# A change to a kernel

A Trainium2 kernel in raw Bass. Each change is traced through the code before it is run; then its result is given, and at the end why.

## The inputs

From the reference program:

~~~python
D_MODEL = 1024
BATCH = 1
SEQ = 2048
DEPTH = 1
DEC_BATCH = 1
DEC_SEQ = 512
PAST_LEN = 128
N_META = 16
EPS = 1e-6
CONV_WIDTH = 3 * D_MODEL // 8
CONV_HEADS = 6
POOL_GROUPS = 4
POOL_WINDOWS = (2, 4, 8, 16)
POOL_WIDTH = 3 * D_MODEL // 8
POOL_GROUP_DIM = POOL_WIDTH // POOL_GROUPS
FOURIER_HEADS = 4
FOURIER_WIDTH = D_MODEL - CONV_WIDTH - POOL_WIDTH
FOURIER_HEAD_DIM = FOURIER_WIDTH // FOURIER_HEADS
MIX_WIDTH = CONV_WIDTH + POOL_WIDTH + FOURIER_WIDTH
IN_WIDTH = 3 * CONV_WIDTH + POOL_WIDTH + FOURIER_WIDTH
D_FF = -(-8 * D_MODEL // (3 * 256)) * 256
kernel_name = "hymba_conv_pool_fourier_encoder"
_drawn_inputs = setup_inputs
def setup_inputs(seed: int = 0) -> dict:
    key = jax.random.key(seed)
    ks = jax.random.split(key, 16)
    f32 = jnp.float32
    nrm = lambda k, shape, s: jax.random.normal(k, shape, f32) * s
    return {
        "x_prompt": nrm(ks[0], (BATCH, SEQ, D_MODEL), 1.0),
        "x_sample": nrm(ks[1], (DEC_BATCH, DEC_SEQ, D_MODEL), 1.0),
        "meta_tokens": nrm(ks[2], (N_META, D_MODEL), 1.0),
        "norm1_g": 1.0 + nrm(ks[3], (DEPTH, D_MODEL), 0.02),
        "w_in": nrm(ks[4], (DEPTH, D_MODEL, IN_WIDTH), D_MODEL ** -0.5),
        "conv_w": nrm(ks[5], (DEPTH, 3, CONV_WIDTH), 3 ** -0.5),
        "pool_w": nrm(ks[6], (DEPTH, POOL_GROUPS, POOL_GROUP_DIM, POOL_GROUP_DIM), POOL_GROUP_DIM ** -0.5),
        "pool_scale": 1.0 + nrm(ks[7], (DEPTH, POOL_WIDTH), 0.1),
        "mix_g": 1.0 + nrm(ks[8], (DEPTH, MIX_WIDTH), 0.02),
        "w_out": nrm(ks[9], (DEPTH, MIX_WIDTH, D_MODEL), MIX_WIDTH ** -0.5),
        "norm2_g": 1.0 + nrm(ks[10], (DEPTH, D_MODEL), 0.02),
        "w_gate_up": nrm(ks[11], (DEPTH, D_MODEL, 2 * D_FF), D_MODEL ** -0.5),
        "w_down": nrm(ks[12], (DEPTH, D_FF, D_MODEL), D_FF ** -0.5),
        "final_g": 1.0 + nrm(ks[13], (D_MODEL,), 0.02),
    }
def setup_inputs(seed=0):
    import zlib
    import numpy as np
    out = dict(_drawn_inputs(seed))
    spreads = {}
    factors = {'norm1_g': 2.941, 'mix_g': 3.879, 'norm2_g': 5.215, 'final_g': 2.739}
    for name, (base, spread) in spreads.items():
        noise = np.random.default_rng([zlib.crc32(name.encode()), seed]).standard_normal(out[name].shape)
        drawn = base * np.exp(spread * noise) if base else spread * noise
        out[name] = __import__('jax').numpy.asarray(drawn.astype(out[name].dtype))
    for name, factor in factors.items():
        out[name] = (out[name] * factor).astype(out[name].dtype)
    return out
~~~

## The kernel

This version passes the check below. Parts that the changes do not touch are left out, as marked.

~~~python
from contextlib import ExitStack
import numpy as np
import concourse.bass as bass
from concourse import mybir
from concourse.alu_op_type import AluOpType as ALU
ACT = mybir.ActivationFunctionType
F32 = mybir.dt.float32
F32R = mybir.dt.float32r
P = 128
D = 1024
KD = D // P
META = 16
SEQ, DEC = 2048, 512
L1, L2 = META + SEQ, META + DEC
T = 512
NT = T // P
NB1 = SEQ // T
NBLK = (SEQ + DEC) // T
CONV = 3 * D // 8
HALO = 8
GROUP = CONV // 4
FOUR = D - 2 * CONV
HD = FOUR // 4
DFF = -(-8 * D // (3 * 256)) * 256
MF = DFF // P
EPS = 1e-6
NPAN = 3 * CONV // P
KCH, NCH = 344, 3
K2 = L2 // 2
# ... lines 30 to 36 stand in the diff
HALVES = (428, 428, 424)
SEQ_AT = (0, 428, 856)
TOKEN_AT = (1704, 848, 0)
HSEQ = sum(HALVES)
GU_ITER = HF * len(HALVES)
GU_UNITS = 2 * FORMS * GU_ITER
UNIT_RING = 8
PAIRS = ((0, 4), (4, 3), (7, 3))
GROUP_OF = (0, 0, 0, 1, 1, 1, 2, 2)
# ... lines 46 to 51 left out
class Chain:
    def __init__(self, eng, sem, base=0):
        self.eng, self.sem, self.base, self.n = eng, sem, base, 0
# ... lines 55 to 58 left out
class Forms:
    T1, T3, T2, T4 = range(4)
    B11, B12, B21, B22 = range(4)
    def __init__(self, nc, ctx, name, quadrants, sums, pieces):
        self.made = [ctx.enter_context(nc.semaphore(f"{name}_{s}_waves_made")) for s in ("even", "odd")]
        self.pieces = pieces
        view = lambda a, q: a[q, :, :, :].rearrange("m p n -> (m p n)").rearrange("(c a n) -> c a n", c=pieces, n=2048)
        self.quadrant = lambda q: view(quadrants, q)
        self.sums = lambda t: view(sums, t)
# ... lines 68 to 74 left out
    def wave(self, pool, w, piece):
        T1, T3, T2, T4, q = self.T1, self.T3, self.T2, self.T4, self.quadrant
# ... lines 77 to 98 left out
    def all_made(self, eng):
        self.wait(eng, 6)
        self.wait(eng, 7)
def project(nc, c, gu, ident, half, eps, tail, tail_stored):
    W = META + T
    with ExitStack() as ctx:
        sb = lambda n, s, d=F32: ctx.enter_context(nc.sbuf_tensor(n + "_sb", s, d))
        sem = lambda n: ctx.enter_context(nc.semaphore(n))
        w_hi = sb("w_in_hi", [P, NPAN + 5, KD, P], F32R)
        w_lo = sb("w_in_lo", [P, NPAN + 5, KD, P], F32R)
# ... lines 109 to 113 left out
        junk = sb("junk", [P, D])
# ... lines 115 to 117 left out
        rstd = sb("rstd", [P, NT])
# ... lines 119 to 129 left out
        bank = ctx.enter_context(nc.psum_tensor("proj_bank", [P, 8, 512], F32))
        flat = lambda a: a.rearrange("p t n -> p (t n)")
        raw = [flat(a[:, :, :])[:, 0:D] for a in (gated, outer, zp)]
# ... lines 133 to 488 left out
        def _(pe):
# ... lines 490 to 554 left out
                        transpose(tile(r + 1, t), t)
# ... lines 556 to 561 stand in the diff
        sem = lambda n: ctx.enter_context(nc.semaphore(n))
        self.c = c
        self.w_raw = sb("w_raw", [P, RING, D])
        self.w_hi = sb("w_panel_hi", [P, RING, D], F32R)
        self.w_lo = sb("w_panel_lo", [P, RING, D], F32R)
        self.v_hi = sb("v_hi", [P, KD, T], F32R)
        self.v_lo = sb("v_lo", [P, KD, T], F32R)
        self.mx = sb("mix_raw", [P, 2, T])
        self.mix_g = sb("mix_g_cols", [P, KD])
        self.squares = sb("mix_squares", [P, 3, T])
        self.group_means = sb("group_means", [P, 3])
        self.g_landed = sem("mix_g_landed")
        self.w_landed = [sem(f"w_landed{i}") for i in range(RING)]
        self.w_hi_made, self.w_lo_made, self.w_used = sem("w_hi_made"), sem("w_lo_made"), sem("w_used")
        self.m_hi_made, self.m_lo_made = sem("m_hi_made"), sem("m_lo_made")
        self.squares_step, self.m_used = sem("squares_step"), sem("m_used")
        self.f_stored, self.f_last_stored = sem("f_stored"), sem("f_last_stored")
        self.first_raw = None
        self.first_landed = [sem(f"first_mix_landed{k}") for k in range(KD)]
# ... lines 581 to 594 left out
    def square_mix(self, pool, k):
        g, raw = GROUP_OF[k], self.raw_mix(k)
# ... lines 597 to 605 left out
    def load_panel(self, sp, n):
        sp.wait_ge(self.w_lo_made, n + 1)
        sp.dma_start(self.w_raw[:, n % RING, :], self.c["w_panels"][n % KD, :, :]).then_inc(self.w_landed[n % RING], 16)
    def split_panel_hi(self, act, n):
        s = n % RING
        act.wait_ge(self.w_landed[s], 16 * (n // RING + 1))
        act.wait_ge(self.w_used, n + 1)
        act.activation(self.w_hi[:, s, :], self.w_raw[:, s, :], ACT.Copy).then_inc(self.w_hi_made, 1)
    def split_panel_lo(self, dve, n):
        s = n % RING
# ... lines 616 to 622 stand in the diff
    assert L2 // 2 % P + 1 == EXTRA and TILES2 == PIECE and TILES1 % PIECE == 0
    SLOTS = 3
    CH = KCH
# ... lines 626 to 644 stand in the diff
        partner = feed.w_raw.rearrange("p s (a n) -> p (s a) n", n=FOUR)[:, 0:TILES, :]
        diff = [feed.squares.rearrange("p g (a n) -> p (g a) n", n=FOUR)[:, i:i + PIECE, :] for i in (0, PIECE)]
# ... lines 647 to 663 left out
        feed.first_raw = [xf_rows[:, k, :] for k in range(TILES * FOUR // T)]
# ... lines 665 to 677 left out
        def chunks(step, chunk_end, eng, after=None):
# ... lines 679 to 884 left out
        def _(pe):
# ... lines 886 to 898 left out
            def step(ch, i, ti, n):
# ... lines 900 to 903 left out
                last = ti in (TILES2 - 1, TILES - 1)
# ... lines 905 to 912 left out
            def chunk_end(ch, n):
# ... lines 914 to 929 left out
                if not is_last(ch):
                    step(ch + 1, HEAD - 1, S1[HEAD - 1], CH)
# ... lines 932 to 955 stand in the diff
        mix_landed = feed.first_landed
        sq_made = sem("mix_sq_made")
        stat_done, ms_made, rs_made = sem("stat_done"), sem("mix_ms_made"), sem("mix_rs_made")
# ... lines 959 to 968 stand in the diff
        def _(sp):
            def h_load(b, t):
                if b >= 2:
                    sp.wait_ge(h_stored, 16 * NT * (b - 1))
                    sp.wait_ge(v_made, NT * (b - 2) + t + 1)
                sp.dma_start(h[:, b % 2, t, :], c["x"][token(b) + P * t:token(b) + P * t + P, :])\
                    .then_inc(h_landed[t], 16)
            def mix_load(b, k):
                if b >= 2:
                    sp.wait_ge(m_lo_made, KD * (b - 1) + k + 3)
# ... lines 979 to 991 stand in the diff
            sp.wait_ge(m_used, KD + 2)
            sp.wait_ge(m_lo_made, KD + 2)
            sp.wait_ge(feed.f_stored, 32 * NCH)
            sp.wait_ge(feed.f_last_stored, 32)
            for b in range(NBLK):
# ... lines 997 to 1021 stand in the diff
            def group_rstd(b):
                pool.wait_ge(ms_made, b + 1)
                pool.tensor_tensor(rs_now[:, :], ms_now[:, :], half[:, 0:12], ALU.pow).then_inc(rs_made, 1)
# ... lines 1025 to 1054 left out
        def _(act):
            def square_rows(b, t):
                act.wait_ge(proj_read, 24 * b + 16 + 2 * t + 2)
                if NT * b + t:
                    act.wait_ge(squared, NT * b + t)
                if b:
                    act.wait_ge(rstd_made, NT * (b - 1) + t + 1)
                act.activation(junk[:, :], h[:, b % 2, t, :], ACT.Square, scale=D ** -0.5, accum_out=msq[:, t:t + 1])\
                    .then_inc(squared, 1)
# ... lines 1064 to 1069 stand in the diff
                    act.activation(vt[:, 4 * g:4 * g + 4, P * t:P * t + P],
                                   bank[:, BANKS[j], :].rearrange("p (k n) -> p k n", k=4), ACT.Copy).then_inc(vt_made, 1)
            def mix_hi(b, k):
                act.wait_ge(mix_landed[k], 16 * b + 16)
                act.wait_ge(w_used, KD * (b - 1) + k + 1 + RING)
                act.activation(v_hi[:, k, :], raw(b, k), ACT.Copy, scale=feed.mix_g[:, k:k + 1])\
                    .then_inc(feed.m_hi_made, 1)
            for b in range(NBLK):
                for q in range(KD):
                    if b and q == 6:
                        v_out(b - 1)
# ... lines 1081 to 1088 stand in the diff
        @block.vector
        def _(dve):
            def proj_add(b, g, j):
# ... lines 1092 to 1096 left out
                part = h[:, b % 2, t, 512 * n:512 * n + 512]
# ... lines 1098 to 1120 left out
            for b in range(NBLK):
# ... lines 1122 to 1125 left out
                for q in range(KD):
                    if q == LAST[0]:
                        dve.wait_ge(rs_made, b + 1)
# ... lines 1129 to 1136 stand in the diff
                        v_norm(b - 1, 2)
                        v_norm(b - 1, 3)
            for t in range(NT):
                v_norm(NBLK - 1, t)
        @block.tensor
# ... lines 1142 to 1150 stand in the diff
                    pe.wait_ge(sq_made, SQUARES * b)
# ... lines 1152 to 1168 left out
            for b in range(NBLK):
                statistics(b)
# ... lines 1171 to 1177 stand in the diff
                                pe.wait_ge(proj_read, 24 * (b - 1) + 16 + j + 1)
# ... lines 1179 to 1185 left out
                    ins.then_inc(w_used, 1)
# ... lines 1187 to 1193 stand in the diff
                        pe.wait_ge(vt_made, 8 * (b - 1) + j + 1)
# ... lines 1195 to 1201 left out
def row_ranges(pair, right):
    out, lo = [], P * pair
    for at, n, token in zip(SEQ_AT, HALVES, TOKEN_AT):
        a, b = max(lo, at), min(lo + P, at + n)
# ... lines 1206 to 1221 stand in the diff
               ((0, 1, ALU.add), (1, 1, ALU.add)),
               ((1, 1, ALU.add), (1, 0, ALU.subtract)),
# ... lines 1224 to 1228 left out
    def reads_through(g, i):
        return reads_before(g) + (i + 1) * len(UPDATES[g % FORMS])
# ... lines 1231 to 1249 stand in the diff
        a_hi = sb("act_hi", [P, SLOTS, UNIT], F32R)
# ... lines 1251 to 1262 stand in the diff
        c21_made, sr_made, right_made = sem("c21_made"), sem("right_silu_made"), sem("right_made")
# ... lines 1264 to 1266 left out
        h_landed = [sem(f"h_landed_{i}") for i in range(2)]
        acc_read = sem("acc_read")
# ... lines 1269 to 1283 stand in the diff
        def slot(u):
            return (GU_UNITS + u) % SLOTS
        def unit_landed(u):
            earlier = len(range(slot(u), GU_UNITS, SLOTS))
            return 16 * earlier + 32 * ((GU_UNITS + u) // SLOTS + 1 - earlier)
        def w_lo_by(u):
            return GU_UNITS + (u // 2 if u >= 0 else u) + 1
        def acc(g, i):
            return bank[:, ((6, 7, 0, 3), (2, 5, 1, 4))[g % 2][i], :]
        def down_weights(u):
            f, k = divmod(u % UNITS, HF)
            at = ((c["w_down_q"], dn.B11), (c["down_sums"], dn.T2), (c["down_sums"], dn.T1), (c["down_sums"], dn.T3),
# ... lines 1296 to 1311 left out
        N_TILES = 2 * sum(n for _, n in PAIRS)
        @block.sync
# ... lines 1314 to 1340 stand in the diff
                if i + 2 + tiles_before(1) > ITER - 1 and i < ITER - 2 and f == 0 and y == 0:
                    sp.wait_ge(v_lo_made, FORMS * len(HALVES))
                    h_load(0, i + 2 + tiles_before(1) - ITER)
            dn.all_made(sp)
            for u in range(ALL):
                k, v = divmod(u, UNITS)
                first, n = PAIRS[k]
# ... lines 1348 to 1365 left out
        def _(pool):
            for i in range(ITER):
                k, m = divmod(i, HF)
                n, at = HALVES[k], SEQ_AT[k]
# ... lines 1370 to 1395 left out
        @block.scalar
# ... lines 1397 to 1403 stand in the diff
                if u >= SLOTS:
                    act.wait_ge(used, u - SLOTS + 1)
                act.activation(w_hi[:, s, :], raw[:, s, :], ACT.Copy).then_inc(w_hi_made, 1)
            def v_split(k, f):
                n = HALVES[k]
# ... lines 1409 to 1423 stand in the diff
                elif f == 4:
# ... lines 1425 to 1427 left out
                    act.activation(sl[:, y, 0:n], bank[:, a_of(y), 0:n], ACT.Silu).then_inc(sl_made, 1)
# ... lines 1429 to 1431 left out
            def down_w_split(u):
                s = slot(u)
                act.wait_ge(w_landed[s], unit_landed(u))
                if u + 1 < ALL:
                    act.wait_ge(w_landed[s + 1], unit_landed(u + 1))
                act.wait_ge(used, GU_UNITS + min(u + 2, ALL) - SLOTS)
                e = s + 2 if u + 1 < ALL else s + 1
                act.activation(w_hi[:, s:e, :], raw[:, s:e, :], ACT.Copy).then_inc(w_hi_made, 1)
            def a_split(u):
                s, w = slot(u), P * PAIRS[u // UNITS][1]
                act.wait_ge(w_landed[s], unit_landed(u))
                if u >= SLOTS:
                    act.wait_ge(used, GU_UNITS + u - SLOTS + 1)
                else:
                    act.wait_ge(used, 2 * FORMS * (ITER - 1) + 4 * FREED)
                act.activation(a_hi[:, s, 0:w], a_raw[:, s, 0:w], ACT.Copy).then_inc(a_hi_made, 1)
# ... lines 1448 to 1454 stand in the diff
                n = tiles_before(k) + r * PAIRS[k][1] + i
                act.wait_ge(acc_read, reads_through(FORMS * k + 5 + r, i))
                if n:
# ... lines 1458 to 1464 stand in the diff
                w_split(2 * q)
                w_split(2 * q + 1)
            for u in range(GU_UNITS):
                w_split(u + AHEAD)
                read_out(u)
                i, f, y = place(u)
                if i == 0 and y == 0 and AT[f] + 3 < FORMS:
# ... lines 1472 to 1477 stand in the diff
                if 70 <= v < 70 + PAIRS[k][1]:
# ... lines 1479 to 1481 left out
            for i in range(PAIRS[-1][1]):
                square_rows(len(PAIRS) - 1, 1, i)
        @block.vector
# ... lines 1485 to 1491 stand in the diff
                dve.tensor_tensor(w_lo[:, s, :], raw[:, s, :], w_hi[:, s, :].bitcast(F32), ALU.subtract)\
# ... lines 1493 to 1512 stand in the diff
                if f == 1:
# ... lines 1514 to 1523 left out
            def act_sums(i):
# ... lines 1525 to 1533 left out
            def read_out(u):
# ... lines 1535 to 1548 left out
                elif f == 5:
# ... lines 1550 to 1553 left out
                    dve.wait_ge(a_stored, 16 * FORMS * i)
                    dve.tensor_tensor(left[:, y, 0:n], u2[:, y, 0:n], sl[:, y, 0:n], ALU.mult).then_inc(left_made, 1)
                    if y == 1:
                        right_half(i, 0)
                elif f == 0 and i:
                    if y == 0:
# ... lines 1560 to 1579 stand in the diff
                if f == 0:
                    dve.wait_ge(h_landed[k % 2], pieces_landed(k))
# ... lines 1582 to 1588 stand in the diff
                if n == 0:
                    dve.wait_ge(gf_landed, 16)
# ... lines 1591 to 1597 stand in the diff
                w_split(2 * q)
                w_split(2 * q + 1)
            early_sums(0)
            for u in range(GU_UNITS):
# ... lines 1602 to 1606 left out
                if i % HF == HF - 2 and i + 2 < ITER and f == 2 and y == 0:
                    early_sums(i // HF + 1)
                if y == 0 and (i + 1) % HF == 0 and i + 1 < ITER and f:
# ... lines 1610 to 1617 stand in the diff
                f, i = divmod(v, HF)
                if f and i < PAIRS[k][1]:
# ... lines 1620 to 1626 left out
            last = len(PAIRS) - 1
# ... lines 1628 to 1677 left out
def build(nc, c):
    with ExitStack() as ctx:
        ident = ctx.enter_context(nc.sbuf_tensor("ident_sb", [P, P], F32))
        half = ctx.enter_context(nc.sbuf_tensor("minus_half_sb", [P, 12], F32))
        eps = ctx.enter_context(nc.sbuf_tensor("eps_sb", [P, 1], F32))
        tail = ctx.enter_context(nc.sbuf_tensor("mix_tails_sb", [P, 6, HALO], F32))
        tail_stored = ctx.enter_context(nc.semaphore("tail_stored"))
# ... lines 1685 to 1695 stand in the diff
def constants():
    k = {"ident": np.eye(P, dtype=np.float32), "reversal": np.eye(P, dtype=np.float32)[::-1].copy(),
# ... lines 1698 to 1708 left out
    for name, length, freqs, chunks in (("table1", L1, NCH * KCH, NCH), ("table2", L2, K2, 1)):
        at, width = np.arange(1, length // 2 + 1), freqs // chunks
        full = len(at) // P * P
        out = np.zeros((chunks, full // P + 1, P, 2 * width), np.float32)
        for n in range(chunks):
            f = np.arange(1 + n * width, 1 + (n + 1) * width)
            out[n, :-1] = dft_tables(length, at[:full], f).reshape(-1, P, 2 * width)
            last = np.append(at[full:], 0)
# ... lines 1717 to 1719 left out
def kernel(x_prompt, x_sample, meta_tokens, norm1_g, w_in, conv_w, pool_w, pool_scale, mix_g, w_out, norm2_g,
# ... lines 1721 to 1751 left out
    c["gu_sums"] = nc.dram_tensor("gu_sums", [4, MF, P, UNIT], F32).ap()
    c["down_sums"] = nc.dram_tensor("down_sums", [4, HF, P, UNIT], F32).ap()
    c["h1"] = nc.dram_tensor("h1", [SEQ + DEC, D], F32).ap()
    c["vT"] = nc.dram_tensor("vT", [D, SEQ + DEC], F32).ap()
    c["act_forms"] = nc.dram_tensor("act_forms", [FORMS, HF, P, HSEQ], F32).ap()
    c["xf"] = nc.dram_tensor("xf", [L1 + L2, FOUR], F32).ap()
# ... lines 1758 to 1762 left out
~~~

## The check

Each version is built for the chip and then run in the instruction-level simulator with its race detector on. The run must end, and the outputs must be finite and agree with the reference within bounds. A version can fail by a data race, a semaphore race, a deadlock, NaN or inf, wrong values, a read of memory that it has not written, or a refusal by the build. The simulator fills memory that was never written with NaN and refuses most reads of bytes that still belong to an earlier tile.

## Change 1, to the kernel above

~~~diff
--- before.py
+++ after.py
@@ -30,7 +30,6 @@
 WINDOWS = (2, 4, 8, 16)
 RING = 4
 START = (0, 1, 2, 3)
-PANELS = NBLK * KD
 HF = MF // 2
 FORMS = 7
 UNIT = D // 2
@@ -556,6 +555,32 @@
             rounds(pe, body)
 def first_token(b):
     return T * (0 - b) + T * (NBLK - 1)
+AX, A21, A22, A11, A12 = range(5)
+TURN = (0, 4, 6, 1, 2, 3, 5)
+def v_source(k, where):
+    row, right = {A11: (0, 0), A21: (0, 1), A22: (512, 1), A12: (512, 0)}[where]
+    return row, TOKEN_AT[k] + right * HALVES[k]
+class Seam:
+    def __init__(self, nc, ctx, c, gu):
+        sem = lambda n: ctx.enter_context(nc.semaphore(n))
+        self.c, self.gu = c, gu
+        self.raw = ctx.enter_context(nc.sbuf_tensor("unit_raw_sb", [P, UNIT_RING, UNIT], F32))
+        self.v_first = ctx.enter_context(nc.sbuf_tensor("v_first_sb", [P, 2, 4, max(HALVES)], F32))
+        self.vt_stored = sem("vt_stored")
+        self.v_landed = [sem(f"v_landed{i}") for i in range(4)]
+        self.w_landed = [sem(f"unit_landed{i}") for i in range(UNIT_RING)]
+        self.loaded = KD - 2
+        self.vt_all = 16 * (NBLK - 1 + NT)
+    def place(self, u):
+        i, r = divmod(u, 2 * FORMS)
+        return i, TURN[r // 2], r % 2
+    def weights(self, u):
+        gu, c = self.gu, self.c
+        i, f, y = self.place(u)
+        m = i % HF + HF * y
+        at = ((c["w_gu_q"], gu.B11), (c["gu_sums"], gu.T2), (c["gu_sums"], gu.T1), (c["gu_sums"], gu.T3),
+              (c["w_gu_q"], gu.B21), (c["w_gu_q"], gu.B22), (c["gu_sums"], gu.T4))[f]
+        return at[0][at[1], m, :, :]
 class Feed:
     def __init__(self, nc, ctx, c):
         sb = lambda n, s, d=F32: ctx.enter_context(nc.sbuf_tensor(n + "_sb", s, d))
@@ -616,7 +641,7 @@
         dve.wait_ge(self.w_hi_made, n + 1)
         dve.tensor_tensor(self.w_lo[:, s, :], self.w_raw[:, s, :], self.w_hi[:, s, :].bitcast(F32), ALU.subtract)\
             .then_inc(self.w_lo_made, 1)
-def fourier(nc, c, feed, tail_stored):
+def fourier(nc, c, feed, seam, tail_stored):
     EXTRA = L1 // 2 % P + 1
     TILES1, TILES2 = L1 // 2 // P + 1, L2 // 2 // P + 1
     TILES, PIECE = TILES1 + TILES2, 3
@@ -626,19 +651,22 @@
     with ExitStack() as ctx:
         sb = lambda n, s, d=F32: ctx.enter_context(nc.sbuf_tensor(n + "_sb", s, d))
         sem = lambda n: ctx.enter_context(nc.semaphore(n))
-        xf = sb("xf", [P, TILES, FOUR])
+        ring = seam.raw.rearrange("p s n -> p (s n)")
+        xf = ring[:, 0:TILES * FOUR].rearrange("p (t n) -> p t n", t=TILES)
+        odd = ring[:, TILES * FOUR:TILES * FOUR + 2 * CH].rearrange("p (m n) -> p m n", m=2)
+        TABLES = SLOTS * 2 * CH
+        spare = seam.v_first.rearrange("p a k n -> p (a k n)")
+        raw = spare[:, 0:TABLES].rearrange("p (s a n) -> p s a n", s=SLOTS, a=2)
+        fwd = spare[:, TABLES:TABLES + 2 * CH].rearrange("p (m n) -> p m n", m=2)
         x_hi = sb("xf_folded_hi", [P, 2, TILES, FOUR], F32R)
         x_lo = sb("xf_folded_lo", [P, 2, TILES, FOUR], F32R)
         heads = sb("head_tables", [P, 2, P])
         b_hi = sb("head_hi", [P, 2, P], F32R)
         b_lo = sb("head_lo", [P, 2, P], F32R)
-        raw = sb("table_raw", [P, SLOTS, 2, CH])
         t_hi = sb("table_hi", [P, SLOTS, 2, CH], F32R)
         t_lo = sb("table_lo", [P, SLOTS, 2, CH], F32R)
         pq_hi = sb("pq_hi", [P, 4, CH], F32R)
         pq_lo = sb("pq_lo", [P, 4, CH], F32R)
-        odd = sb("odd_part", [P, 2, CH])
-        fwd = sb("f_forward", [P, 2, CH])
         rev = sb("f_reversed", [P, 2, CH])
         bank = ctx.enter_context(nc.psum_tensor("dft_bank", [P, 8, 512], F32))
         reversal = sb("reversal", [P, P])
@@ -932,24 +960,25 @@
                 if isinstance(ch, int) and ch == 0:
                     pe.wait_ge(xf_lo_made, 2 * PIECES)
             chunks(step, chunk_end, pe, lambda ch, i: turn_round(1) if ch == 0 and i == 0 else None)
-def outproj(nc, c, feed, ident, half, eps):
+def outproj(nc, c, gu, feed, seam, ident, half, eps):
     BANKS = (4, 5, 6, 7, 0, 1, 2, 3)
     FIRST_TURN = (*range(1, 8), 0)
     SQUARES = 13
     with ExitStack() as ctx:
         sb = lambda n, s, d=F32: ctx.enter_context(nc.sbuf_tensor(n + "_sb", s, d))
         sem = lambda n: ctx.enter_context(nc.semaphore(n))
-        h = sb("h", [P, 2, NT, D])
         stage = sb("stage", [P, NT, D])
-        vt = sb("v_turned", [P, KD, T])
-        mx2 = sb("mix_raw2", [P, KD - 2, T])
-        junk = sb("h_junk", [P, D])
+        w_hi2, w_lo2 = (sb(n, [P, KD - RING, D], F32R) for n in ("w_rest_hi", "w_rest_lo"))
         square = sb("square", [P, T])
         g2 = sb("norm2", [P, D])
         ms_now, rs_now = sb("mix_mean_sq", [P, 12]), sb("rs_now", [P, 12])
         msq, ms, rstd = sb("h_mean_sq", [P, NT]), sb("h_ms", [P, NT]), sb("h_rstd", [P, NT])
+        h = sb("h", [P, 2, NT, D])
+        mx2 = seam.raw[:, 0:KD - 2, :]
+        junk = seam.raw[:, KD - 2:KD, :].rearrange("p a n -> p (a n)")
         bank = ctx.enter_context(nc.psum_tensor("out_bank", [P, 8, 512], F32))
-        w_hi, w_lo, v_hi, v_lo, squares = feed.w_hi, feed.w_lo, feed.v_hi, feed.v_lo, feed.squares
+        v_hi, v_lo, squares = feed.v_hi, feed.v_lo, feed.squares
+        vt = feed.w_raw.rearrange("p s (a n) -> p (s a) n", n=T)
         w_lo_made, w_used, m_lo_made, m_used = feed.w_lo_made, feed.w_used, feed.m_lo_made, feed.m_used
         g2_landed = sem("g2_landed")
         h_landed = [sem(f"h_landed{i}") for i in range(NT)]
@@ -959,10 +988,14 @@
         proj_done, proj_read = sem("proj_done"), sem("proj_read")
         squared, rstd_step, rstd_made = sem("h_squared"), sem("h_rstd_step"), sem("h_rstd_made")
         v_made, transposed, vt_made = sem("v_made"), sem("v_transposed"), sem("vt_made")
-        vt_stored, h_stored = sem("vt_stored"), sem("h_stored")
+        vt_stored, h_stored = seam.vt_stored, sem("h_stored")
         block = ctx.enter_context(nc.Block())
         def token(b):
             return SEQ - T * b
+        def panel(k):
+            first = k < RING
+            return [w[:, k - (0 if first else RING), :] for w in
+                    ((feed.w_hi, feed.w_lo) if first else (w_hi2, w_lo2))]
         def raw(b, k):
             return feed.mx[:, k, :] if k < 2 else mx2[:, k - 2, :]
         @block.sync
@@ -979,13 +1012,20 @@
                     sp.wait_ge(sq_made, SQUARES * (b - 1))
                 sp.dma_start(raw(b, k), c["mixT"][P * k:P * k + P, token(b) + META:token(b) + META + T])\
                     .then_inc(mix_landed[k], 16)
-            def panel(n):
-                if n < PANELS:
-                    feed.load_panel(sp, n)
             def vt_store(b):
                 sp.wait_ge(vt_made, 8 * b + 8)
                 sp.dma_start(c["vT"][:, token(b):token(b) + T].rearrange("(k p) n -> p k n", p=P), vt[:, :, :])\
                     .then_inc(vt_stored, 16)
+            def first_v_load(where):
+                row, at = v_source(0, where)
+                sp.dma_start(seam.v_first[:, where - A11, :, :], c["vT"][row:row + 512, at:at + HALVES[0]].rearrange("(k p) n -> p k n", p=P))\
+                    .then_inc(seam.v_landed[where - 1], 16)
+            def first_units():
+                sp.wait_ge(m_lo_made, KD * NBLK + 2)
+                sp.wait_ge(sq_made, SQUARES * (NBLK - 1))
+                gu.all_made(sp)
+                for u in range(KD - 2):
+                    sp.dma_start(mx2[:, u, :], seam.weights(u)).then_inc(seam.w_landed[u], 16)
             sp.dma_start(g2[:, :], c["norm2_rows"]).then_inc(g2_landed, 16)
             for t in range(NT):
                 h_load(0, t)
@@ -997,25 +1037,26 @@
                 if b + 1 < NBLK:
                     for k in range(KD):
                         mix_load(b + 1, k)
-                for q in (0, 1):
-                    panel(KD * b + KD + q)
                 if b + 1 < NBLK:
                     for t in range(NT):
                         h_load(b + 1, t)
-                for q in (2, 3):
-                    panel(KD * b + KD + q)
-                for q in (4, 5):
-                    panel(KD * b + KD + q)
                 if b:
                     vt_store(b - 1)
+                if b == 3:
+                    sp.wait_ge(vt_stored, 32)
+                    first_v_load(A11)
+                    first_v_load(A12)
+                if b == NBLK - 1:
+                    first_units()
                 for t in range(NT):
                     sp.wait_ge(proj_read, 24 * b + 16 + 2 * t + 2)
                     sp.dma_start(c["h1"][token(b) + P * t:token(b) + P * t + P, :], h[:, b % 2, t, :])\
                         .then_inc(h_stored, 16)
-                for q in (6, 7):
-                    panel(KD * b + KD + q)
-            vt_store(NBLK - 1)
-            sp.wait_ge(vt_stored, 16 * NBLK)
+            for t in range(NT):
+                sp.wait_ge(vt_made, 8 * (NBLK - 1) + 2 * t + 2)
+                at = token(NBLK - 1) + P * t
+                sp.dma_start(c["vT"][:, at:at + P].rearrange("(k p) n -> p k n", p=P), vt[:, :, P * t:P * t + P])\
+                    .then_inc(vt_stored, 16)
             sp.wait_ge(h_stored, 16 * NT * NBLK)
         @block.gpsimd
         def _(pool):
@@ -1064,6 +1105,8 @@
             def v_out(b):
                 if b:
                     act.wait_ge(vt_stored, 16 * b)
+                else:
+                    act.wait_ge(w_lo_made, RING + KD)
                 for j in range(8):
                     t, g = j // 2, j % 2
                     act.wait_ge(transposed, 8 * b + j + 1)
@@ -1081,8 +1124,9 @@
                     if q == 6:
                         for t in range(NT):
                             square_rows(b, t)
-                    if KD * b + q + RING < PANELS:
-                        feed.split_panel_hi(act, KD * b + q + RING)
+                    if b == 0 and q < KD - RING:
+                        act.wait_ge(feed.w_landed[q], 32)
+                        act.activation(w_hi2[:, q, :], feed.w_raw[:, q, :], ACT.Copy).then_inc(feed.w_hi_made, 1)
                     if b + 1 < NBLK:
                         mix_hi(b + 1, q)
             v_out(NBLK - 1)
@@ -1129,8 +1173,10 @@
                     if q in (2, 5, 6):
                         for j in range(8):
                             proj_add(b, GROUP_OF[q], j)
-                    if KD * b + q + RING < PANELS:
-                        feed.split_panel_lo(dve, KD * b + q + RING)
+                    if b == 0 and q < KD - RING:
+                        dve.wait_ge(feed.w_hi_made, RING + q + 1)
+                        dve.tensor_tensor(w_lo2[:, q, :], feed.w_raw[:, q, :], w_hi2[:, q, :].bitcast(F32), ALU.subtract)\
+                            .then_inc(feed.w_lo_made, 1)
                     if b + 1 < NBLK:
                         mix_lo(b + 1, q)
                     if b and q == 0:
@@ -1142,9 +1188,9 @@
         def _(pe):
             pe.wait_ge(feed.g_landed, 32)
             def product(b, k, j, first, last):
-                t, n, s = j // 2, j % 2, k % RING
+                t, n = j // 2, j % 2
                 return split_product(pe, bank[:, BANKS[j], :], [x[:, k, P * t:P * t + P] for x in (v_hi, v_lo)],
-                                     [w[:, s, 512 * n:512 * n + 512] for w in (w_hi, w_lo)], first, last)
+                                     [w[:, 512 * n:512 * n + 512] for w in panel(k)], first, last)
             def statistics(b):
                 if b:
                     pe.wait_ge(proj_read, 24 * (b - 1) + 16 + 1)
@@ -1171,7 +1217,8 @@
                 for k in range(KD - 2):
                     g = GROUP_OF[k]
                     pe.wait_ge(m_lo_made, KD * b + k + 3)
-                    pe.wait_ge(w_lo_made, KD * b + k + 1 + RING)
+                    if b == 0:
+                        pe.wait_ge(w_lo_made, k + 1 + RING)
                     for j in FIRST_TURN if k == 0 else range(8):
                         if k == 0:
                             if b:
@@ -1187,7 +1234,8 @@
                     if b and k == LAST[1]:
                         transposes(b - 1, 24 * b + 8)
                 pe.wait_ge(m_lo_made, KD * b + KD + 2)
-                pe.wait_ge(w_lo_made, KD * b + KD + RING)
+                if b == 0:
+                    pe.wait_ge(w_lo_made, KD + RING)
                 for j in range(8):
                     pe.wait_ge(proj_read, 24 * b + 8 + j + 1)
                     if b:
@@ -1206,16 +1254,14 @@
         if a < b:
             out.append((a - lo, b - lo, token + a - at + (n if right else 0)))
     return out
-def swiglu(nc, c, gu, dn, half, eps):
+def swiglu(nc, c, gu, dn, seam, half, eps):
     HM, SLOTS, AHEAD = max(HALVES), UNIT_RING, 6
     ITER, UNITS = GU_ITER, FORMS * HF
     ALL = UNITS * len(PAIRS)
-    A11, A21, A22, A12, AX = range(5)
     E_, N6, D_, S3 = range(1, 5)
     a_of, b_of, c_of = (lambda y: 3 * y), (lambda y: 3 * y + 1), (lambda y: 3 * y + 2)
     g_of = lambda y: 6 + y
     ACC = (a_of, b_of, c_of, b_of, a_of, c_of, g_of)
-    TURN = (0, 4, 6, 1, 2, 3, 5)
     AT = tuple(TURN.index(f) for f in range(FORMS))
     UPDATES = (((0, 0, ALU.add), (0, 1, ALU.subtract), (1, 0, ALU.add), (1, 1, ALU.subtract)),
                ((0, 1, ALU.add), (1, 1, ALU.add), (1, 0, ALU.subtract)),
@@ -1231,19 +1277,19 @@
     with ExitStack() as ctx:
         sb = lambda n, s, d=F32: ctx.enter_context(nc.sbuf_tensor(n + "_sb", s, d))
         sem = lambda n: ctx.enter_context(nc.semaphore(n))
-        raw = sb("gu_raw", [P, SLOTS, UNIT])
+        s1, u2, u3, sl = (sb(n, [P, 2, HM]) for n in ("s1", "u2", "u3", "silu"))
+        sb("gap_after_silu", [P, RING * D - 8 * HM])
         w_hi, w_lo = (sb(n, [P, SLOTS, UNIT], F32R) for n in ("gu_hi", "gu_lo"))
-        s1, u2, u3, sl, left, right = (sb(n, [P, 2, HM]) for n in ("s1", "u2", "u3", "silu", "act_left", "act_right"))
-        asum = sb("act_sums", [P, 3, HM])
+        left, right, asum = (sb(n, [P, m, HM]) for n, m in (("act_left", 2), ("act_right", 2), ("act_sums", 3)))
         msq, ms, rstd = (sb(n, [P, 4]) for n in ("y_mean_sq", "y_ms", "y_rstd"))
+        raw = seam.raw
+        V_FORM, RING_SIZE = FORMS * 4 * HM, SLOTS * UNIT
+        FREED = -(-RING_SIZE // (4 * HM))
         with ExitStack() as first:
             early = lambda n, s, d=F32: first.enter_context(nc.sbuf_tensor(n + "_sb", s, d))
-            vraw = early("v_raw", [P, 5, 4, HM])
             vf_hi, vf_lo = (early(n, [P, FORMS, 4, HM], F32R) for n in ("v_form_hi", "v_form_lo"))
-        V_RAW, V_FORM, RING_SIZE = 5 * 4 * HM, FORMS * 4 * HM, SLOTS * UNIT
-        h_even = sb("h_even", [P, 2, PAIRS[0][1], D])
-        sb("gap_after_v_raw", [P, V_RAW - 2 * PAIRS[0][1] * D])
-        FREED = -(-RING_SIZE // (4 * HM))
+            v_rest = early("v_rest", [P, 3, 4, HM])
+        v_part = lambda where, n: (v_rest[:, where, :, 0:n] if where < A11 else seam.v_first[:, where - A11, :, 0:n])
         a_raw = sb("act_raw", [P, SLOTS, UNIT])
         junk = sb("y_junk", [P, D])
         sb("gap_after_junk", [P, FREED * 4 * HM - RING_SIZE - D])
@@ -1251,12 +1297,21 @@
         y_tile = sb("y_tiles", [P, 2, D])
         sb("gap_after_y_tiles", [P, V_FORM - FREED * 4 * HM - RING_SIZE - 2 * D])
         a_lo = sb("act_lo", [P, SLOTS, UNIT], F32R)
-        h = (h_even, sb("h_odd", [P, 2, PAIRS[1][1], D]))
+        h_odd = sb("h_odd", [P, 2, PAIRS[1][1], D])
         gf = sb("final", [P, D])
+        sb("gap_after_final", [P, V_FORM - RING_SIZE - 2 * PAIRS[1][1] * D - D])
+        FIVE = 12 * HM // D
+        h_five = sb("h_even", [P, FIVE, D])
+        h_three = seam.v_first.rearrange("p a k n -> p (a k n)")[:, 0:3 * D].rearrange("p (t n) -> p t n", t=3)
+        def h(k, r, i):
+            if k % 2:
+                return h_odd[:, r, i, :]
+            t = PAIRS[0][1] * r + i
+            return h_five[:, t, :] if t < FIVE else h_three[:, t - FIVE, :]
         bank = ctx.enter_context(nc.psum_tensor("gu_bank", [P, 8, 512], F32))
-        w_landed = [sem(f"unit_landed{i}") for i in range(SLOTS)]
+        w_landed, v_landed, vt_stored = seam.w_landed, seam.v_landed, seam.vt_stored
         w_hi_made, w_lo_made, used = sem("gu_hi_made"), sem("gu_lo_made"), sem("gu_used")
-        v_landed, v_summed = [sem(f"v_landed{i}") for i in range(4)], sem("v_summed")
+        v_summed = sem("v_summed")
         v_hi_made, v_lo_made = sem("v_form_hi_made"), sem("v_form_lo_made")
         s1_made, u2_made, u3_made, c22_made = sem("s1_made"), sem("u2_made"), sem("u3_made"), sem("c22_made")
         sl_made, c12_made, left_made = sem("silu_made"), sem("c12_made"), sem("left_made")
@@ -1269,15 +1324,7 @@
         squared, rstd_step, rstd_made, y_made = sem("y_squared"), sem("y_rstd_step"), sem("y_rstd_made"), sem("y_made")
         y_stored = [sem(f"y_stored{i}") for i in range(2)]
         block = ctx.enter_context(nc.Block())
-        def place(u):
-            i, r = divmod(u, 2 * FORMS)
-            return i, TURN[r // 2], r % 2
-        def gu_weights(u):
-            i, f, y = place(u)
-            m = i % HF + HF * y
-            at = ((c["w_gu_q"], gu.B11), (c["gu_sums"], gu.T2), (c["gu_sums"], gu.T1), (c["gu_sums"], gu.T3),
-                  (c["w_gu_q"], gu.B21), (c["w_gu_q"], gu.B22), (c["gu_sums"], gu.T4))[f]
-            return at[0][at[1], m, :, :]
+        place, gu_weights = seam.place, seam.weights
         V_SOURCE = (A11, AX, A21, A11, A12, AX, A22)
         V_SUM = (0, N6, E_, D_, 0, S3, 0)
         V_LOAD_AT = {2: A11, 4: A12, 6: A21, 8: A22}
@@ -1314,27 +1361,25 @@
         def _(sp):
             def v_load(k, where):
                 n = HALVES[k]
-                row, at = {A11: (0, 0), A21: (0, n), A22: (512, n), A12: (512, 0)}[where]
-                sp.dma_start(vraw[:, where, :, 0:n], c["vT"][row:row + 512, TOKEN_AT[k] + at:TOKEN_AT[k] + at + n]
-                             .rearrange("(k p) n -> p k n", p=P)).then_inc(v_landed[where], 16)
+                row, at = v_source(k, where)
+                sp.dma_start(v_part(where, n), c["vT"][row:row + 512, at:at + n]
+                             .rearrange("(k p) n -> p k n", p=P)).then_inc(v_landed[where - 1], 16)
             def h_load(k, n):
                 if k >= 2:
                     sp.wait_ge(y_made, tiles_before(k - 1))
                 r, i = tile_of(k, n)
                 for p0, p1, row in row_ranges(PAIRS[k][0] + i, r):
-                    sp.dma_start(h[k % 2][p0:p1, r, i, :], c["h1"][row:row + p1 - p0, :]).then_inc(h_landed[k % 2], 16)
-            v_load(0, A11)
-            gu.all_made(sp)
+                    sp.dma_start(h(k, r, i)[p0:p1, :], c["h1"][row:row + p1 - p0, :]).then_inc(h_landed[k % 2], 16)
+            v_load(0, A22)
+            v_load(0, A21)
             for u in range(GU_UNITS):
                 if u >= SLOTS:
                     sp.wait_ge(w_lo_made, u - SLOTS + 1)
-                sp.dma_start(raw[:, u % SLOTS, :], gu_weights(u)).then_inc(w_landed[u % SLOTS], 16)
+                if u >= seam.loaded:
+                    sp.dma_start(raw[:, u % SLOTS, :], gu_weights(u)).then_inc(w_landed[u % SLOTS], 16)
                 i, f, y = place(u)
-                if u == 1:
-                    v_load(0, A12)
-                elif u == 3:
-                    v_load(0, A21)
-                    v_load(0, A22)
+                if u == 2 * FORMS:
+                    sp.wait_ge(vt_stored, seam.vt_all)
                 if i % HF in V_LOAD_AT and f == 0 and y == 0 and i // HF + 1 < len(HALVES):
                     sp.wait_ge(v_lo_made, FORMS * (i // HF + 1))
                     v_load(i // HF + 1, V_LOAD_AT[i % HF])
@@ -1397,7 +1442,8 @@
         def _(act):
             def w_split(u):
                 if u >= GU_UNITS:
-                    splits(u - GU_UNITS)
+                    if u % 2 == 0:
+                        down_w_split(u - GU_UNITS)
                     return
                 s = u % SLOTS
                 act.wait_ge(w_landed[s], 16 * (u // SLOTS + 1))
@@ -1409,15 +1455,17 @@
                 if V_SUM[f]:
                     act.wait_ge(v_summed, 4 * k + V_SUM[f])
                 else:
-                    act.wait_ge(v_landed[V_SOURCE[f]], 16 * (k + 1))
+                    act.wait_ge(v_landed[V_SOURCE[f] - 1], 16 * (k + 1))
                 if k:
                     act.wait_ge(used, 2 * FORMS * (HF * k - 1) + 2 * AT[f] + 2)
-                act.activation(vf_hi[:, AT[f], :, 0:n], vraw[:, V_SOURCE[f], :, 0:n], ACT.Copy).then_inc(v_hi_made, 1)
+                act.activation(vf_hi[:, AT[f], :, 0:n], v_part(V_SOURCE[f], n), ACT.Copy).then_inc(v_hi_made, 1)
             def read_out(u):
                 i, f, y = place(u)
                 n, past = HALVES[i // HF], 2 * (i - 1) + y + 1
                 if f == 0:
                     act.wait_ge(used, u + 1)
+                    if u == 0:
+                        act.wait_ge(vt_stored, seam.vt_all)
                     if i:
                         act.wait_ge(right_made, past)
                     act.activation(s1[:, y, 0:n], bank[:, a_of(y), 0:n], ACT.Copy).then_inc(s1_made, 1)
@@ -1448,7 +1496,7 @@
             def splits(u):
                 if u >= ALL:
                     return
-                if u % 2 == 0:
+                if u % 2 == 0 and u >= AHEAD:
                     down_w_split(u)
                 a_split(u)
             def square_rows(k, r, i):
@@ -1458,7 +1506,7 @@
                     act.wait_ge(squared, n)
                 if n >= 4:
                     act.wait_ge(rstd_made, n - 3)
-                act.activation(junk[:, :], h[k % 2][:, r, i, :], ACT.Square, scale=D ** -0.5,
+                act.activation(junk[:, :], h(k, r, i), ACT.Square, scale=D ** -0.5,
                                accum_out=msq[:, n % 4:n % 4 + 1]).then_inc(squared, 1)
             for q, f in enumerate(TURN[:3]):
                 v_split(0, f)
@@ -1472,6 +1520,8 @@
                     v_split(0, TURN[AT[f] + 3])
                 if i % HF == HF - 1 and y == 1 and i + 1 < ITER:
                     v_split(i // HF + 1, f)
+            for u in range(AHEAD):
+                a_split(u)
             for u in range(ALL):
                 k, v = divmod(u, UNITS)
                 splits(u + AHEAD)
@@ -1485,7 +1535,8 @@
         def _(dve):
             def w_split(u):
                 if u >= GU_UNITS:
-                    splits(u - GU_UNITS)
+                    if u % 2 == 0:
+                        down_w_split(u - GU_UNITS)
                     return
                 s = u % SLOTS
                 dve.wait_ge(w_hi_made, u + 1)
@@ -1493,20 +1544,20 @@
                     .then_inc(w_lo_made, 1)
             def v_sum(k, what):
                 n = HALVES[k]
-                part = lambda slot: vraw[:, slot, :, 0:n]
+                part = lambda slot: v_part(slot, n)
                 out, x, y = ((A21, A21, A22), (AX, A11, A21), (A11, A22, AX), (AX, A12, AX))[what - 1]
                 if what != E_:
                     dve.wait_ge(v_summed, 4 * k + what - 1)
                 if what in (D_, S3):
                     dve.wait_ge(v_lo_made, FORMS * k + AT[1] + 1)
                 for where in {E_: (A21, A22), N6: (A11,), D_: (), S3: (A12,)}[what]:
-                    dve.wait_ge(v_landed[where], 16 * (k + 1))
+                    dve.wait_ge(v_landed[where - 1], 16 * (k + 1))
                 dve.tensor_tensor(part(out), part(x), part(y), ALU.subtract).then_inc(v_summed, 1)
             def v_split(k, f):
                 n = HALVES[k]
                 dve.wait_ge(v_hi_made, FORMS * k + AT[f] + 1)
                 q = AT[f]
-                dve.tensor_tensor(vf_lo[:, q, :, 0:n], vraw[:, V_SOURCE[f], :, 0:n], vf_hi[:, q, :, 0:n].bitcast(F32),
+                dve.tensor_tensor(vf_lo[:, q, :, 0:n], v_part(V_SOURCE[f], n), vf_hi[:, q, :, 0:n].bitcast(F32),
                                   ALU.subtract).then_inc(v_lo_made, 1)
             def v_step(k, f):
                 v_split(k, f)
@@ -1560,20 +1611,25 @@
                         right_half(i - 1, 1)
                     else:
                         act_sums(i - 1)
-            def splits(u):
-                if u >= ALL:
-                    return
+            def down_w_split(u):
+                s = slot(u)
+                e = s + 2 if u + 1 < ALL else s + 1
+                dve.wait_ge(w_hi_made, w_lo_by(u))
+                dve.tensor_tensor(w_lo[:, s:e, :], raw[:, s:e, :], w_hi[:, s:e, :].bitcast(F32), ALU.subtract)\
+                    .then_inc(w_lo_made, 1)
+            def a_split(u):
                 s, w = slot(u), P * PAIRS[u // UNITS][1]
-                if u % 2 == 0:
-                    e = s + 2 if u + 1 < ALL else s + 1
-                    dve.wait_ge(w_hi_made, w_lo_by(u))
-                    dve.tensor_tensor(w_lo[:, s:e, :], raw[:, s:e, :], w_hi[:, s:e, :].bitcast(F32), ALU.subtract)\
-                        .then_inc(w_lo_made, 1)
                 dve.wait_ge(a_hi_made, u + 1)
                 if u == 0:
                     dve.wait_ge(used, 2 * FORMS * (ITER - 1) + 2 * FREED)
                 dve.tensor_tensor(a_lo[:, s, 0:w], a_raw[:, s, 0:w], a_hi[:, s, 0:w].bitcast(F32), ALU.subtract)\
                     .then_inc(a_lo_made, 1)
+            def splits(u):
+                if u >= ALL:
+                    return
+                if u % 2 == 0:
+                    down_w_split(u)
+                a_split(u)
             def update(k, f, i):
                 g = FORMS * k + f
                 dve.wait_ge(used, GU_UNITS + UNITS * k + HF * (f + 1))
@@ -1582,7 +1638,7 @@
                 else:
                     dve.wait_ge(acc_read, reads_before(g))
                 for r, c_half, op in UPDATES[f]:
-                    part = h[k % 2][:, r, i, UNIT * c_half:UNIT * c_half + UNIT]
+                    part = h(k, r, i)[:, UNIT * c_half:UNIT * c_half + UNIT]
                     dve.tensor_tensor(part, part, acc(g, i), op).then_inc(acc_read, 1)
             def y_norm(k, r, i):
                 n = tiles_before(k) + r * PAIRS[k][1] + i
@@ -1591,7 +1647,7 @@
                 dve.wait_ge(rstd_made, n + 1)
                 if n >= 2:
                     dve.wait_ge(y_stored[n % 2], y_stored_by(n - 2))
-                dve.scalar_tensor_tensor(out=y_tile[:, n % 2, :], in0=h[k % 2][:, r, i, :], scalar=rstd[:, n % 4:n % 4 + 1],
+                dve.scalar_tensor_tensor(out=y_tile[:, n % 2, :], in0=h(k, r, i), scalar=rstd[:, n % 4:n % 4 + 1],
                                          in1=gf[:, :], op0=ALU.mult, op1=ALU.mult).then_inc(y_made, 1)
             for q, f in enumerate(TURN[:3]):
                 v_step(0, f)
@@ -1610,8 +1666,12 @@
                     v_step((i + 1) // HF, TURN[AT[f] - 1])
                 if y == 0 and i and i % HF == 0 and f == 0:
                     v_step(i // HF, TURN[-1])
+            a_split(0)
+            a_split(1)
             right_half(ITER - 1, 1)
             act_sums(ITER - 1)
+            for u in range(2, AHEAD):
+                a_split(u)
             for u in range(ALL):
                 k, v = divmod(u, UNITS)
                 splits(u + AHEAD)
@@ -1685,11 +1745,12 @@
         gu = Forms(nc, ctx, "gate_up_sums", c["w_gu_q"], c["gu_sums"], 4)
         dn = Forms(nc, ctx, "down_sums", c["w_down_q"], c["down_sums"], 2)
         project(nc, c, gu, ident, half, eps, tail, tail_stored)
+        seam = Seam(nc, ctx, c, gu)
         with ExitStack() as early:
             feed = Feed(nc, early, c)
-            fourier(nc, c, feed, tail_stored)
-            outproj(nc, c, feed, ident, half, eps)
-        swiglu(nc, c, gu, dn, half, eps)
+            fourier(nc, c, feed, seam, tail_stored)
+            outproj(nc, c, gu, feed, seam, ident, half, eps)
+        swiglu(nc, c, gu, dn, seam, half, eps)
 def dft_tables(length, rows, freqs):
     turns = (rows[:, None] * freqs[None, :]) % length * (2 * np.pi / length)
     return (np.stack([np.cos(turns), np.sin(turns)], axis=1) / np.sqrt(length)).astype(np.float32)
~~~

### Trace

**1. Hunks in order.**
- `PANELS` goes.
- `Seam` arrives. It owns `raw` [P,8,512], `v_first` [P,2,4,428], `vt_stored`, four `v_landed`, eight `w_landed`, `loaded`=6 and `vt_all`=16·(4+4)=128.
- `fourier`: `xf`, `odd`, table `raw` and `fwd` become views of the seam.
- `outproj`: `mx2` and `junk` are views of `seam.raw`, and `vt` is a view of `feed.w_raw`. Panels 4..7 get `w_hi2`/`w_lo2`, and panel reloads go. `first_v_load` and `first_units` are new. The last vt store becomes four, with no wait in the block.
- `swiglu`: tensors are re-laid, `h` is a function, the first loads are skipped, `vt_stored` is waited late, and `a_split` is separated from `down_w_split`.
- `build` creates the seam after `project`.

**2. View sizes.** TILES=9+3=12, so `xf` takes 3072 floats and `odd` 688. Together that is 3760 of 4096. Table `raw` takes 3·2·344=2064 and `fwd` 688, so 2752 of 3424. `mx2` is six rows of 512, and T = UNIT = 512. `vt` is 4×(2×512) = 8 rows. All fit.

**3. Are panels 4..7 complete without reloads?** The old ACT split at b=0, q=0 was n=4, with `w_landed[0]` at 32 and `w_hi_made` 5 for DVE. The new waits are `w_landed[q], 32` and `RING + q + 1`, the same numbers. PE waits `k + 1 + RING` at b=0 and `KD + RING`=12 for panel 7. The dropped `w_used` wait protected a ring slot. The destination is now fresh, and panels 0..3 are never overwritten. `mix_hi` keeps its own `w_used` wait, and PE still increments it.

**4. Does `vt` overwrite panel bytes still being read?** `v_out(0)` runs at b=1, q=6 and waits `w_lo_made` 12, which is reached only after DVE's last subtraction. ACT's own reads of `w_raw` precede those through `w_hi_made`. Closed by `act.wait_ge(w_lo_made, RING + KD)`.

**5. Can `vt_stored >= 32` at b=3 be met by parts of stores 0, 1 and 2?** SP has issued store 2 by then. Store 2 waits `vt_made` 24, and those writes come from `v_out(2)`, which first waits `vt_stored` 32. Store 2 therefore cannot contribute. The same holds for `v_out(4)` at 64, because the four final stores need `vt_made` 34 and up. The total is 64+64=128=`vt_all`.

**6. Do the early v loads read finished tokens?** Block b stores tokens 2048−512b onwards. A11/A12 cover 1704..2132, blocks 0 and 1, complete at 32. A22/A21 at the start of `swiglu` cover 2132..2560, block 0. Later halves are loaded from i=2 (u=28) on, after SP's wait for 128 at u=14. Columns of the still-flying last store are 0..512, disjoint.

**7. `v_landed[where - 1]`.** AX=0 never indexes it. A21, A22, A11, A12 give 0..3, and every printed wait uses the same shift. `v_part` maps 0..2 to `v_rest` and 3, 4 to `v_first`.

**8. Do `first_units` overwrite block 4's mix?** They wait `m_lo_made` 8·5+2=42, all splits, and `sq_made` 13·4=52. `mix_load(b)` uses 13·(b−1) to protect block b−1, so 52 covers block 4. Both come from work queued in b=3 or earlier stages, not from h1 stores. `gu.all_made(sp)` comes earlier than before. The pool lines making those waves are left out, though `swiglu`'s pool opens directly with its iteration loop. Slots 6 and 7 are `junk`, loaded only in `swiglu`. In `swiglu`, u=8 waits `w_lo_made` 1, so slot 0's semaphore goes 16 then 32 in order.

**9. Fourier stores still flying into `outproj`.** `fwd` is in `v_first`, written at b=3, after SP's `f_stored` and `f_last_stored` waits. `rev` starts after 6144·2+768+4128+2752=19936 floats of the fourier area. In `outproj`, `h` starts at about 4096·3+512+1024+24+12=13860, so `rev` lies at about 6076..6764 of `h`, inside `h[:, 1]`. The unguarded `h_load(0, t)` touches only 0..4096 of `h`. `h_load(1, t)` follows the waits. Closed.

**10. The last vt stores read `w_raw` after Feed is freed.** Feed's first tensor follows the seam, as does `s1` in `swiglu`. `s1`,`u2`,`u3`,`sl` plus the gap total 3424+672=4096 floats, exactly `w_raw`. The first write, `s1` at u=0, waits `vt_stored` 128. `sl` follows on ACT. DVE's first writes of `u2` and `u3` are left out.

**11. Space.** Outer small tensors take 128+12+1+48=189 floats and the seam 7520. Printed Feed is 12288+8192+1024+8+1536+3=23051. `outproj` is 13860+8192=22052. The sum is 52812 floats, 211248 bytes, against about 212,800, leaving about 1,600. Rounding the few small tensors costs a couple of hundred bytes. `swiglu` is 189+7520+4096+8192+2996+12+29104=52109 floats, 208436 bytes. Printed `fourier` is 51512 floats, 206048 bytes. It fits, assuming no sizeable tensor stands in unseen Feed or fourier lines.

**12. `swiglu` overlays.** FREED=3 and V_FORM=11984. Late tensors are `a_raw` 0..4096, `junk` to 5120, gap 16, `a_hi` 5136..9232, `y_tile` to 11280, gap 704, `a_lo` 11984..16080, `h_odd` to 22224, `gf` to 23248, gap 720, then `h_five` at 23968, exactly over `v_rest` (5120 of 5136). `h_three` takes 3072 of 3424. `h_load(0, ·)` starts at i=23 behind `v_lo_made` 21, the last read of raw v. For k=2, t=4r+i is at most 6.

**13. Moved `a_split`: is there a cycle?** ACT does down pairs 0, 2, 4 ahead, then a 0..5 after its last read-out. DVE does a 0, 1 before `right_half(32, 1)`. ACT's `right_made` waits reach only 64, from iteration 31. `a_hi` waits `used` 448+12=460, and PE needs only read-outs already queued before. Pair 0's activation columns 0..512 lie in halves 0 and 1, so they do not need iteration 32's sums. Order per semaphore stays 0,1,2... and `w_lo_by` is unchanged. `slot(0)`=6, so pairs never cross slot 8.

**14. Weighing.** No printed line gives a fault. The riskiest new access is the store from `vt` outliving its block. It is closed by the exact overlay and `act.wait_ge(vt_stored, seam.vt_all)`. The remaining doubt is unseen `u2`/`u3` writes, the placement of the gate-up waves, and the margin of about 1,600 bytes. The forecast is a pass.

Verdict before the run: it passes the check (chance of passing: 77 in 100).

### Result

The version passed the check. It also gave the right result on a Trainium2 chip.

## Why change 1 passed

A near version read memory that it had not written, or went out of bounds:

~~~text
RuntimeError: Attempt to read data for sbuf tensor v_raw_sb (id: 84) accessed memory that's potentially conflicting with
  - first_v_sb (line 964, 
~~~

From that version to this one (the hunks that bear on the fault; 9 others are left out):

~~~diff
--- before.py
+++ after.py
@@ -557,5 +557,4 @@
     return T * (0 - b) + T * (NBLK - 1)
 AX, A21, A22, A11, A12 = range(5)
-V_RAW_AT = 2 * NT * D - 3 * 4 * HALVES[0]
 TURN = (0, 4, 6, 1, 2, 3, 5)
 def v_source(k, where):
@@ -566,4 +565,6 @@
         sem = lambda n: ctx.enter_context(nc.semaphore(n))
         self.c, self.gu = c, gu
+        self.raw = ctx.enter_context(nc.sbuf_tensor("unit_raw_sb", [P, UNIT_RING, UNIT], F32))
+        self.v_first = ctx.enter_context(nc.sbuf_tensor("v_first_sb", [P, 2, 4, max(HALVES)], F32))
         self.vt_stored = sem("vt_stored")
         self.v_landed = [sem(f"v_landed{i}") for i in range(4)]
@@ -970,14 +974,7 @@
         ms_now, rs_now = sb("mix_mean_sq", [P, 12]), sb("rs_now", [P, 12])
         msq, ms, rstd = sb("h_mean_sq", [P, NT]), sb("h_ms", [P, NT]), sb("h_rstd", [P, NT])
-        mx2 = sb("mix_raw2", [P, KD - 2, T])
-        junk = sb("h_junk", [P, D])
         h = sb("h", [P, 2, NT, D])
-        top = sb("first_v", [P, 2, 4, HALVES[0]])
-        v_last = h[:, 1, :, :].rearrange("p t n -> p (t n)")
-        v_size = 4 * HALVES[0]
-        AT_A21 = V_RAW_AT + v_size - NT * D
-        first_v = {A21: v_last[:, AT_A21:AT_A21 + v_size].rearrange("p (k n) -> p k n", k=4),
-                   A22: v_last[:, AT_A21 + v_size:AT_A21 + 2 * v_size].rearrange("p (k n) -> p k n", k=4),
-                   A11: top[:, 0, :, :], A12: top[:, 1, :, :]}
+        mx2 = seam.raw[:, 0:KD - 2, :]
+        junk = seam.raw[:, KD - 2:KD, :].rearrange("p a n -> p (a n)")
         bank = ctx.enter_context(nc.psum_tensor("out_bank", [P, 8, 512], F32))
         v_hi, v_lo, squares = feed.v_hi, feed.v_lo, feed.squares
@@ -1022,5 +1019,5 @@
             def first_v_load(where):
                 row, at = v_source(0, where)
-                sp.dma_start(first_v[where], c["vT"][row:row + 512, at:at + HALVES[0]].rearrange("(k p) n -> p k n", p=P))\
+                sp.dma_start(seam.v_first[:, where - A11, :, :], c["vT"][row:row + 512, at:at + HALVES[0]].rearrange("(k p) n -> p k n", p=P))\
                     .then_inc(seam.v_landed[where - 1], 16)
             def first_units():
@@ -1052,8 +1049,4 @@
                 if b == NBLK - 1:
                     first_units()
-                    sp.wait_ge(h_stored, 16 * NT * (NBLK - 1))
-                    sp.wait_ge(v_made, NT * (NBLK - 1))
-                    first_v_load(A22)
-                    first_v_load(A21)
                 for t in range(NT):
                     sp.wait_ge(proj_read, 24 * b + 16 + 2 * t + 2)
@@ -1294,6 +1289,6 @@
             early = lambda n, s, d=F32: first.enter_context(nc.sbuf_tensor(n + "_sb", s, d))
             vf_hi, vf_lo = (early(n, [P, FORMS, 4, HM], F32R) for n in ("v_form_hi", "v_form_lo"))
-            early("later_raw", [P, RING_SIZE + V_RAW_AT])
-            vraw = early("v_raw", [P, 5, 4, HM])
+            v_rest = early("v_rest", [P, 3, 4, HM])
+        v_part = lambda where, n: (v_rest[:, where, :, 0:n] if where < A11 else seam.v_first[:, where - A11, :, 0:n])
         a_raw = sb("act_raw", [P, SLOTS, UNIT])
         junk = sb("y_junk", [P, D])
@@ -1364,5 +1363,5 @@
                 n = HALVES[k]
                 row, at = v_source(k, where)
-                sp.dma_start(vraw[:, where, :, 0:n], c["vT"][row:row + 512, at:at + n]
+                sp.dma_start(v_part(where, n), c["vT"][row:row + 512, at:at + n]
                              .rearrange("(k p) n -> p k n", p=P)).then_inc(v_landed[where - 1], 16)
             def h_load(k, n):
@@ -1371,5 +1370,7 @@
                 r, i = tile_of(k, n)
                 for p0, p1, row in row_ranges(PAIRS[k][0] + i, r):
-                    sp.dma_start(h[k % 2][p0:p1, r, i, :], c["h1"][row:row + p1 - p0, :]).then_inc(h_landed[k % 2], 16)
+                    sp.dma_start(h(k, r, i)[p0:p1, :], c["h1"][row:row + p1 - p0, :]).then_inc(h_landed[k % 2], 16)
+            v_load(0, A22)
+            v_load(0, A21)
             for u in range(GU_UNITS):
                 if u >= SLOTS:
@@ -1458,5 +1459,5 @@
                 if k:
                     act.wait_ge(used, 2 * FORMS * (HF * k - 1) + 2 * AT[f] + 2)
-                act.activation(vf_hi[:, AT[f], :, 0:n], vraw[:, V_SOURCE[f], :, 0:n], ACT.Copy).then_inc(v_hi_made, 1)
+                act.activation(vf_hi[:, AT[f], :, 0:n], v_part(V_SOURCE[f], n), ACT.Copy).then_inc(v_hi_made, 1)
             def read_out(u):
                 i, f, y = place(u)
@@ -1544,5 +1545,5 @@
             def v_sum(k, what):
                 n = HALVES[k]
-                part = lambda slot: vraw[:, slot, :, 0:n]
+                part = lambda slot: v_part(slot, n)
                 out, x, y = ((A21, A21, A22), (AX, A11, A21), (A11, A22, AX), (AX, A12, AX))[what - 1]
                 if what != E_:
@@ -1557,5 +1558,5 @@
                 dve.wait_ge(v_hi_made, FORMS * k + AT[f] + 1)
                 q = AT[f]
-                dve.tensor_tensor(vf_lo[:, q, :, 0:n], vraw[:, V_SOURCE[f], :, 0:n], vf_hi[:, q, :, 0:n].bitcast(F32),
+                dve.tensor_tensor(vf_lo[:, q, :, 0:n], v_part(V_SOURCE[f], n), vf_hi[:, q, :, 0:n].bitcast(F32),
                                   ALU.subtract).then_inc(v_lo_made, 1)
             def v_step(k, f):
~~~

The easiest place to break is the hand-over of the first activation quarters from `outproj` to `swiglu`. `first_v_load(A11)` and `first_v_load(A12)` fill them in one block, and `swiglu` reads them in the next.

In the near version they were written into `top = sb("first_v", ...)`, a tensor of `outproj`, or into views of `h`. They were read as `vraw = early("v_raw", [P, 5, 4, HM])`. Equal addresses did not help: the message refuses a read of `v_raw_sb` because those bytes conflict with `first_v_sb`. That is the stated rule against reading bytes that belong to an earlier tile. Whether that near version would be right on a chip was not run.

Here `Seam` allocates `self.v_first` in the outer stack, after `project` and before `fourier`. `first_v_load` writes `seam.v_first[:, where - A11, :, :]`, and `v_part` reads the same tensor for A11 and A12. A22 and A21 are loaded inside `swiglu` into `v_rest`. The prefetched weights likewise enter and leave through `seam.raw`.

Order also holds. `sp.wait_ge(vt_stored, 32)` covers blocks 0 and 1, and store 2 cannot contribute because `v_out(2)` itself waits for 32. The last stores read `feed.w_raw`, and its bytes under `s1` are protected by `act.wait_ge(vt_stored, seam.vt_all)` at 128.

The trace in hindsight. The forecast was right. Steps 5 to 7 decided most of it: 32 cannot be met by store 2, A11 and A12 come from blocks 0 and 1, and `v_part` sends both to `v_first`. The trace did not ask whether bytes written in `outproj` are read in `swiglu` under the same live tensor, which is what the near version broke.

Recounted and equal: 19936 and 13860 floats in step 9, 52812 and 52109 in step 11, 23968 in step 12, 460 and slot 6 in step 13.

Steps 8 and 10 left the wave order and the `u2`/`u3` writes to omitted lines, and step 11 assumed no large unseen tensor. The pass settles these for the checker, and the chip result was right as well.

To carry over. When a load is moved ahead of a block boundary, check that the bytes are written and later read through one tensor allocated in a scope that outlives both blocks; matching addresses under two names were refused here. Check also which stores can supply the count that the early load waits for.
